# A change to a kernel

A Trainium2 kernel in Tile. Each change is traced through the code before it is run; then its result is given, and at the end why.

## The inputs

From the reference program:

~~~python
D_MODEL = 2048
BATCH = 1
SEQ = 256
DEPTH = 2
N_MIXERS = 2
ATT_GROUPS = ((128, 1), (512, 4), (2048, 16))
N_GROUPS = len(ATT_GROUPS)
HEAD_DIM = 128
HEADS_PER_GROUP = D_MODEL // HEAD_DIM
ATT_WIDTH = HEADS_PER_GROUP * HEAD_DIM
A_IN_COLS = 3 * N_GROUPS * ATT_WIDTH + ATT_WIDTH
BLOCK = 128
N_BUCKETS = 32
MAX_DISTANCE = 2048
CONV_WIDTH = 31
CONV_CH = D_MODEL
B_IN_COLS = 3 * CONV_CH
EPS = 1e-6
N_A = (DEPTH + 1) // 2
N_B = DEPTH // 2
kernel_name = "hybrid_dilated_attn_conformer_conv"
_drawn_inputs = setup_inputs
def setup_inputs(seed: int = 0) -> dict:
    key = jax.random.key(seed)
    ks = jax.random.split(key, 16)
    f32 = jnp.float32
    nrm = lambda k, shape, scale: jax.random.normal(k, shape, f32) * scale
    return {
        "x": nrm(ks[0], (BATCH, SEQ, D_MODEL), 1.0),
        "norm_g": 1.0 + nrm(ks[1], (DEPTH, D_MODEL), 0.02),
        "rel_bias": nrm(ks[2], (N_BUCKETS, N_GROUPS * HEADS_PER_GROUP), 0.3),
        "a_w_in": nrm(ks[3], (N_A, D_MODEL, A_IN_COLS), D_MODEL ** -0.5),
        "a_q_gain": 1.0 + nrm(ks[4], (N_A, N_GROUPS, HEAD_DIM), 0.02),
        "a_k_gain": 1.0 + nrm(ks[5], (N_A, N_GROUPS, HEAD_DIM), 0.02),
        "a_w_out": nrm(ks[6], (N_A, ATT_WIDTH, D_MODEL), ATT_WIDTH ** -0.5),
        "b_w_in": nrm(ks[7], (N_B, D_MODEL, B_IN_COLS), D_MODEL ** -0.5),
        "b_b_in": nrm(ks[8], (N_B, B_IN_COLS), 0.02),
        "b_conv_w": nrm(ks[9], (N_B, CONV_WIDTH, CONV_CH), CONV_WIDTH ** -0.5),
        "b_conv_b": nrm(ks[10], (N_B, CONV_CH), 0.02),
        "b_ln_g": 1.0 + nrm(ks[11], (N_B, CONV_CH), 0.02),
        "b_ln_b": nrm(ks[12], (N_B, CONV_CH), 0.02),
        "b_w_out": nrm(ks[13], (N_B, CONV_CH, D_MODEL), CONV_CH ** -0.5),
        "b_b_out": nrm(ks[14], (N_B, D_MODEL), 0.02),
    }
def setup_inputs(seed=0):
    import zlib
    import numpy as np
    out = dict(_drawn_inputs(seed))
    spreads = {}
    factors = {'norm_g': 4.993,
     'a_q_gain': 8.0,
     'a_k_gain': 8.0,
     'b_b_in': 5.621,
     'b_conv_b': 11.226,
     'b_ln_g': 28.649,
     'b_ln_b': 28.76,
     'b_b_out': 23.864}
    for name, (base, spread) in spreads.items():
        noise = np.random.default_rng([zlib.crc32(name.encode()), seed]).standard_normal(out[name].shape)
        drawn = base * np.exp(spread * noise) if base else spread * noise
        out[name] = __import__('jax').numpy.asarray(drawn.astype(out[name].dtype))
    for name, factor in factors.items():
        out[name] = (out[name] * factor).astype(out[name].dtype)
    return out
~~~

## The kernel

This version passes the check below.

~~~python
import math
from contextlib import ExitStack
import numpy as np
import concourse.bass as bass
import concourse.tile as tile
from concourse import mybir
from concourse.masks import make_identity
from concourse._compat import with_exitstack
F32 = mybir.dt.float32
F32R = mybir.dt.float32r
AF = mybir.ActivationFunctionType
ALU = mybir.AluOpType
AX = mybir.AxisListType
P = 128
D = 2048
S = 256
KT = D // P
NH = 16
NG = 3
DILATION = (1, 4, 16)
WINDOW = (128, 512, 2048)
NSET = 8
CG = 5
TAPS = 31
EPS = 1e-6
NEG = -1.0e30
N_BUCKETS = 32
MAX_DISTANCE = 2048
V_G0, V_G1, V_QG, V_KG, V_BIN = 0, 16, 32, 35, 38
V_CB, V_LG, V_LB, V_BO, V_CW = 86, 102, 118, 134, 150
V_N = V_CW + KT * TAPS
V_HEAD = V_BIN
@with_exitstack
def hybrid_kernel(ctx: ExitStack, tc: tile.TileContext, x_perm, x_nat, vecs, rel, onehot, maskrow,
                  w_in, w_out, v_in, v_out, out):
    nc = tc.nc
    cpool = ctx.enter_context(tc.tile_pool(name="cpool", bufs=1))
    wpool = ctx.enter_context(tc.tile_pool(name="wpool", bufs=5))
    bpool = ctx.enter_context(tc.tile_pool(name="bpool", bufs=1))
    dram = ctx.enter_context(tc.tile_pool(name="dram", bufs=1, space=bass.MemoryType.DRAM))
    psum = ctx.enter_context(tc.tile_pool(name="psum", bufs=1, space=bass.MemoryType.PSUM))
    ctx.enter_context(tc.manual_schedule())
    def bank(tag, name, bufs):
        return psum.tile([P, 512], F32, tag=tag, name=name, bufs=bufs)
    def acc_tile(name):
        return bank("acc", name, 4)
    def t_tile(name):
        return bank("t", name, 2)
    N_A = NSET * CG * 8
    N_WO = N_A + 2 * KT
    N_VI = N_WO + 6 * KT
    N_ALL = N_VI + 2 * KT
    LEAD = 3
    steps = {}
    def at(n, fn, *args):
        steps.setdefault(n, []).append((fn, args))
    units, z_next = [], 0
    for j in range(KT):
        units += [2 * j, 2 * j + 1]
        if j % 2 and j > 2:
            units.append(32 + z_next)
            z_next += 1
    units += [32 + j for j in range(z_next, KT)]
    def source(n):
        if n < N_A:
            return w_in[n]
        if n < N_WO:
            return w_out[n - N_A]
        if n < N_VI:
            return v_in[2 * units[(n - N_WO) // 2] + (n - N_WO) % 2]
        return v_out[n - N_VI]
    def low_engine(n):
        if n < N_WO + 6:
            return nc.gpsimd if N_A + 3 <= n < N_A + 16 else nc.vector
        if n < N_VI - 3:
            return nc.gpsimd
        return nc.vector if n % 3 == 0 else nc.gpsimd
    staged = {}
    def stage(n, parts=1):
        raw = wpool.tile([P, 1024], F32, tag="raw", name=f"raw{n}")
        hi = wpool.tile([P, 1024], F32R, tag="hi", name=f"hi{n}")
        lo = wpool.tile([P, 1024], F32R, tag="lo", name=f"lo{n}")
        for p in range(parts):
            sl = slice(p * 1024 // parts, (p + 1) * 1024 // parts)
            nc.sync.dma_start(raw[:, sl], source(n)[:, sl])
            nc.scalar.copy(hi[:, sl], raw[:, sl])
            low_engine(n).tensor_tensor(lo[:, sl], raw[:, sl], hi[:, sl].bitcast(F32), op=ALU.subtract)
        staged[n] = hi, lo
    vec = cpool.tile([P, V_N], F32, name="vec")
    ident = cpool.tile([P, P], F32, name="ident")
    ones = cpool.tile([P, 1], F32, name="ones")
    nhalf = cpool.tile([P, 4], F32, name="nhalf")
    nc.gpsimd.memset(ones, 1.0)
    nc.gpsimd.memset(nhalf, -0.5)
    def rsqrt_mean(dst, src, count, n):
        nc.gpsimd.tensor_scalar(dst, src, 1.0 / count, EPS, op0=ALU.mult, op1=ALU.add)
        nc.gpsimd.tensor_tensor(dst, dst, nhalf[:, :n], op=ALU.pow)
    xh = bpool.tile([P, KT, S], F32R, tag="xh", name="xh")
    xl = bpool.tile([P, KT, S], F32R, tag="xl", name="xl")
    yh = bpool.tile([P, NH, S], F32R, tag="yh", name="yh")
    yl = bpool.tile([P, NH, S], F32R, tag="yl", name="yl")
    ph1 = ExitStack()
    apool = ph1.enter_context(tc.tile_pool(name="apool", bufs=1))
    r0 = cpool.tile([P, 2], F32, name="r0")
    nr0 = cpool.tile([P, 2], F32, name="nr0")
    gqk = cpool.tile([P, NG], F32, name="gqk")
    ssx = apool.tile([P, S], F32, name="ssx")
    def load_x(c):
        xr = apool.tile([P, 2, S], F32, tag=("sc", "pr")[c % 2], name=f"xr{c}", bufs=2)
        if c == 0:
            nc.sync.dma_start(xr[:, 0:1], x_perm[:, 0:1, :])
            nc.sync.dma_start(vec[:, :V_HEAD], vecs[:, :V_HEAD])
        else:
            nc.sync.dma_start(xr, x_perm[:, c * 2:(c + 1) * 2, :])
        for i in range(2):
            k = c * 2 + i
            if k == 1:
                stage(0, 2)
                nc.sync.dma_start(xr[:, 1:2], x_perm[:, 1:2, :])
            g0 = vec[:, V_G0 + k:V_G0 + k + 1]
            nc.scalar.activation(xh[:, k, :], xr[:, i, :], AF.Copy, scale=g0)
            nc.vector.scalar_tensor_tensor(xl[:, k, :], xr[:, i, :], g0, xh[:, k, :].bitcast(F32),
                                           op0=ALU.mult, op1=ALU.subtract)
        sq = apool.tile([P, 2, S], F32, tag="sq", name=f"xsq{c}", bufs=2)
        nc.gpsimd.tensor_tensor(sq, xr, xr, op=ALU.mult)
        if c == 0:
            nc.gpsimd.tensor_tensor(ssx, sq[:, 0], sq[:, 1], op=ALU.add)
        else:
            nc.gpsimd.tensor_tensor(sq[:, 0], sq[:, 0], sq[:, 1], op=ALU.add)
            nc.gpsimd.tensor_tensor(ssx, ssx, sq[:, 0], op=ALU.add)
    def warm_up():
        ps = t_tile("ps_warm")
        for i in range(16):
            nc.tensor.transpose(ps[:, (i % 4) * P:(i % 4 + 1) * P], ident, ident)
        e = cpool.tile([P, 4], F32, name="e_warm")
        nc.scalar.activation(e, nhalf, AF.Exp)
    def token_sums(ps, c0, src):
        for b in range(2):
            nc.tensor.matmul(ps[:, c0 + b:c0 + b + 1], lhsT=src[:, b * P:(b + 1) * P], rhs=ones, start=True, stop=True)
    def first_norm():
        ps = t_tile("ps_r0")
        token_sums(ps, 0, ssx)
        st = cpool.tile([P, 2], F32, name="st_r0")
        nc.vector.tensor_copy(st, ps[:, :2])
        rsqrt_mean(r0, st, D, 2)
        nc.gpsimd.tensor_scalar(nr0, r0, -1.0, 0.0, op0=ALU.mult, op1=ALU.add)
        nc.vector.scalar_tensor_tensor(gqk, vec[:, V_QG:V_QG + NG], P ** -0.5, vec[:, V_KG:V_KG + NG],
                                       op0=ALU.mult, op1=ALU.mult)
        nc.sync.dma_start(vec[:, V_HEAD:], vecs[:, V_HEAD:])
    btab = dram.tile([NH, 4096], F32, name="btab")
    brow = {}
    def bias_load(f):
        if f == 0:
            brow["rb"] = apool.tile([N_BUCKETS, NG * NH], F32, name="rb")
            nc.sync.dma_start(brow["rb"], rel)
            brow["oh"] = apool.tile([N_BUCKETS, 1024], F32, tag="bt", name="oh", bufs=2)
            brow["row"] = apool.tile([NH, 1024], F32, tag="bt", name="row", bufs=2)
            brow["oh_r"] = apool.tile([N_BUCKETS, 1024], F32R, tag="pp", name="oh_r", bufs=1)
        nc.sync.dma_start(brow["oh"], onehot[:, f * 1024:(f + 1) * 1024])
        nc.sync.dma_start(brow["row"], bass.AP(tensor=maskrow.tensor, offset=maskrow.offset + f * 1024,
                                               ap=[[0, NH], [1, 1024]]))
    def bias_split(f):
        if f == 0:
            brow["hi"] = apool.tile([N_BUCKETS, NG * NH], F32R, name="rb_hi")
            brow["lo"] = apool.tile([N_BUCKETS, NG * NH], F32R, name="rb_lo")
            nc.scalar.copy(brow["hi"], brow["rb"])
            nc.vector.tensor_tensor(brow["lo"], brow["rb"], brow["hi"].bitcast(F32), op=ALU.subtract)
        nc.scalar.copy(brow["oh_r"], brow["oh"])
    def bias_rows(f, half):
        ps = t_tile(f"ps_b{f}_{half}")
        for g, c0, c1 in (((0, 0, 512),), ((1, 0, 256), (2, 256, 512)))[half]:
            for i, part in enumerate(("hi", "lo")):
                nc.tensor.matmul(ps[:NH, c0:c1], lhsT=brow[part][:, g * NH:(g + 1) * NH],
                                 rhs=brow["oh_r"][:, half * 512 + c0:half * 512 + c1], start=i == 0, stop=i == 1)
        row = brow["row"][:, half * 512:(half + 1) * 512]
        nc.vector.tensor_tensor(row, ps[:NH, :], row, op=ALU.add)
    def bias_store(f):
        nc.sync.dma_start(btab[:, f * 1024:(f + 1) * 1024], brow["row"])
    for f in range(4):
        at(8 + 6 * f, bias_load, f)
        at(10 + 6 * f, bias_split, f)
        at(11 + 6 * f, bias_rows, f, 0)
        at(12 + 6 * f, bias_rows, f, 1)
        at(13 + 6 * f, bias_store, f)
    biases = {}
    def load_bias(head):
        bt = apool.tile([P, 2, 512], F32, tag="bt", name=f"bt{head}", bufs=2)
        base = btab[:, :]
        for f in range(4):
            src = bass.AP(tensor=base.tensor, offset=base.offset + head * 4096 + f * 1024,
                          ap=[[1, 64], [128, 8], [1, 64]])
            p0 = (f % 2) * 64
            nc.sync.dma_start(bt[p0:p0 + 64, f // 2, :].rearrange("p (s i) -> p s i", s=8), src)
        biases[head] = bt
    acc_a = {}
    def project(n):
        hi, lo = staged.pop(n)
        cg, kc = divmod(n, 8)
        if kc == 0:
            acc_a[cg] = [acc_tile(f"acc{cg}_{b}") for b in range(2)]
        acc = acc_a[cg]
        for i in range(2):
            k = kc * 2 + i
            wh, wl = hi[:, i * 512:(i + 1) * 512], lo[:, i * 512:(i + 1) * 512]
            for b in range(2):
                sl = slice(b * P, (b + 1) * P)
                nc.tensor.matmul(acc[b], lhsT=xh[:, k, sl], rhs=wh, start=k == 0, stop=False)
                nc.tensor.matmul(acc[b], lhsT=xl[:, k, sl], rhs=wh, start=False, stop=False)
                nc.tensor.matmul(acc[b], lhsT=xh[:, k, sl], rhs=wl, start=False, stop=k == KT - 1)
    class Set:
        pass
    sets = [Set() for _ in range(NSET)]
    for hs in range(NSET):
        sets[hs].qk, sets[hs].qn, sets[hs].rq, sets[hs].pq, sets[hs].pp = {}, {}, {}, {}, {}
        sets[hs].hs = hs
    def qk_sums(hs, g):
        acc = acc_a[hs * CG + g]
        for b in range(2):
            n = f"{hs}_{g}_{b}"
            sq = apool.tile([P, 4, P], F32, tag="sq", name=f"sq{n}", bufs=2)
            nc.scalar.activation(sq, acc[b].rearrange("p (c d) -> p c d", c=4), AF.Square, scale=r0[:, b:b + 1])
            ss = apool.tile([P, 4], F32, tag="ss", name=f"ss{n}", bufs=2)
            nc.vector.tensor_reduce(ss, sq, op=ALU.add, axis=AX.X)
            rq = apool.tile([P, 4], F32, tag="rq", name=f"rq{n}", bufs=2)
            rsqrt_mean(rq, ss, P, 4)
            nc.gpsimd.tensor_scalar(rq, rq, r0[:, b:b + 1], 0.0, op0=ALU.mult, op1=ALU.add)
            sets[hs].rq[g, b] = rq
    def qk_norm(hs, g):
        acc = acc_a.pop(hs * CG + g)
        for b in range(2):
            qn = apool.tile([P, 4, P], F32, tag="qn", name=f"qn{hs}_{g}_{b}", bufs=2)
            nc.vector.tensor_tensor(qn, acc[b].rearrange("p (c d) -> p c d", c=4),
                                    sets[hs].rq[g, b][:, :, None].to_broadcast([P, 4, P]), op=ALU.mult)
            sets[hs].qn[g, b] = qn
    def qk_turn(hs, g, b):
        ps = t_tile(f"psq{hs}_{g}_{b}").rearrange("p (c d) -> p c d", c=4)
        qn = sets[hs].qn.pop((g, b))
        for c in range(4):
            nc.tensor.transpose(ps[:, c, :], qn[:, c, :], ident)
        sets[hs].pq[g, b] = ps
    def qk_split(hs, g, b):
        if b == 0:
            sets[hs].qk[g] = apool.tile([P, 4, 2, S], F32R, tag="qk", name=f"qk{hs}_{g}", bufs=3)
        qk = sets[hs].qk[g]
        ps = sets[hs].pq.pop((g, b))
        sl = slice(b * P, (b + 1) * P)
        qh, ql, kh, kl = qk[:, 0:2, 0, sl], qk[:, 0:2, 1, sl], qk[:, 2:4, 0, sl], qk[:, 2:4, 1, sl]
        nc.scalar.copy(qh, ps[:, 0:2])
        nc.scalar.activation(kh, ps[:, 2:4], AF.Copy, scale=gqk[:, g:g + 1])
        nc.vector.tensor_tensor(ql, ps[:, 0:2], qh.bitcast(F32), op=ALU.subtract)
        nc.vector.scalar_tensor_tensor(kl, ps[:, 2:4], gqk[:, g:g + 1], kh.bitcast(F32), op0=ALU.mult, op1=ALU.subtract)
    def v_split(hs, part, width):
        acc = acc_a[hs * CG + 3 + part]
        out_ = []
        for b in range(2):
            vh = apool.tile([P, width], F32R, tag=f"vh{part}", name=f"vh{hs}_{part}_{b}", bufs=2)
            vl = apool.tile([P, width], F32R, tag=f"vl{part}", name=f"vl{hs}_{part}_{b}", bufs=2)
            nc.scalar.activation(vh, acc[b][:, :width], AF.Copy, scale=r0[:, b:b + 1])
            nc.vector.scalar_tensor_tensor(vl, acc[b][:, :width], r0[:, b:b + 1], vh.bitcast(F32),
                                           op0=ALU.mult, op1=ALU.subtract)
            out_.append((vh, vl))
        if part == 0:
            sets[hs].v01 = out_
        else:
            sets[hs].v2 = out_
    def z_take(hs):
        acc = acc_a.pop(hs * CG + 4)
        sets[hs].zs = []
        for b in range(2):
            zs = apool.tile([P, S], F32, tag="zs", name=f"zs{hs}_{b}", bufs=2)
            nc.scalar.activation(zs, acc[b][:, 256:512], AF.Copy, scale=r0[:, b:b + 1])
            sets[hs].zs.append(zs)
    def z_gate(hs, b):
        zs = sets[hs].zs[b]
        e = apool.tile([P, S], F32, tag="e", name=f"e{hs}_{b}", bufs=2)
        nc.scalar.activation(e, zs, AF.Exp, scale=-1.0)
        nc.vector.tensor_scalar(e, e, 1.0, None, op0=ALU.add)
        nc.vector.reciprocal(e, e)
        nc.vector.tensor_tensor(zs, zs, e, op=ALU.mult)
    class Unit:
        pass
    def scores(u):
        sl = slice(u.b * P, (u.b + 1) * P)
        u.ps = bank("s", f"s{u.n}", 1)
        u.py = t_tile(f"sy{u.n}").rearrange("p (g c k) -> p g c k", g=2, c=2)
        q, k = u.set.qk[0][:, u.h], u.set.qk[0][:, 2 + u.h]
        for n, (i, j) in enumerate(((0, 0), (0, 1), (1, 0))):
            nc.tensor.matmul(u.ps[:, :S], lhsT=q[:, i, sl], rhs=k[:, j, :], start=n == 0, stop=n == 2)
        for g in range(2):
            q, k = u.set.qk[1 + g][:, u.h], u.set.qk[1 + g][:, 2 + u.h]
            nc.tensor.matmul(u.py[:, g], lhsT=q[:, 0, sl], rhs=k[:, :, sl], start=True, stop=False, skip_group_check=True)
            nc.tensor.matmul(u.py[:, g, 0, :], lhsT=q[:, 1, sl], rhs=k[:, 0, sl], start=False, stop=True,
                             skip_group_check=True)
    def softmax(u):
        sc = apool.tile([P, 512], F32, tag="sc", name=f"sc{u.n}", bufs=2)
        u.m = apool.tile([P, 4], F32, tag="m", name=f"m{u.n}", bufs=4)
        bias = biases[u.head][:, u.b, :].rearrange("p (s i) -> p s i", s=8)[:, :, ::-1]
        s8 = sc.rearrange("p (s i) -> p s i", s=8)
        s4 = sc[:, S:].rearrange("p (g k) -> p g k", g=2)
        nc.vector.tensor_tensor(s8[:, 0:4], u.ps[:, :S].rearrange("p (s i) -> p s i", s=4), bias[:, 0:4], op=ALU.add)
        nc.vector.tensor_tensor(s8[:, 4:8].rearrange("p (g s) i -> p g s i", g=2),
                                u.py[:, :, 0, :].rearrange("p g (s i) -> p g s i", s=2),
                                bias[:, 4:8].rearrange("p (g s) i -> p g s i", g=2), op=ALU.add)
        nc.vector.tensor_tensor(s4, s4, u.py[:, :, 1, :], op=ALU.add)
        nc.vector.tensor_reduce(u.m[:, 1:2], sc, op=ALU.max, axis=AX.X, negate=True)
        u.pr = apool.tile([P, 4, P], F32, tag="pr", name=f"pr{u.n}", bufs=2)
        nc.scalar.activation(u.pr.rearrange("p a b -> p (a b)"), sc, AF.Exp, bias=u.m[:, 1:2], accum_out=u.m[:, 2:3])
    def weigh(u):
        nc.vector.reciprocal(u.m[:, 3:4], u.m[:, 2:3])
        pr = u.pr.rearrange("p a b -> p (a b)")
        nc.gpsimd.tensor_scalar(pr, pr, u.m[:, 3:4], 0.0, op0=ALU.mult, op1=ALU.add)
    def turn(u):
        u.pt = t_tile(f"pt{u.n}").rearrange("p (c q) -> p c q", c=4)
        for c in range(4):
            nc.tensor.transpose(u.pt[:, c, :], u.pr[:, c, :], ident)
    def split(u):
        if u.b == 0:
            u.set.pp[u.h] = apool.tile([P, 4, 4, P], F32R, tag="pp", name=f"pp{u.n}", bufs=1)
        pp = u.set.pp[u.h]
        hi, lo = pp[:, :, 1 + u.b, :], pp[:, :, 3 * u.b, :]
        nc.scalar.copy(hi, u.pt)
        nc.vector.tensor_tensor(lo, u.pt, hi.bitcast(F32), op=ALU.subtract)
    def values(st, h):
        pp, v01, v2 = st.pp.pop(h), st.v01, st.v2
        st.po = bank("o", f"o{st.hs}_{h}", 1)
        po = st.po
        cs = slice(h * P, (h + 1) * P)
        for i in range(2):
            vh, vl = v01[i]
            for n, (w, m) in enumerate(((vh, pp[:, i, 1:3, :]), (vh, pp[:, i, 0:4:3, :]), (vl, pp[:, i, 1:3, :]))):
                nc.tensor.matmul(po[:, P:3 * P], lhsT=w[:, cs], rhs=m, start=i == 0 and n == 0, stop=False,
                                 skip_group_check=True)
        for b in range(2):
            q0 = (1 + b) * P
            for i, ((vh, vl), col) in enumerate(((v01[b], 2 + h), (v2[b], h))):
                cs = slice(col * P, (col + 1) * P)
                nc.tensor.matmul(po[:, 2 * b * P:2 * (b + 1) * P], lhsT=vh[:, cs], rhs=pp[:, 2 + i, 2 * b:2 * b + 2, :],
                                 start=False, stop=False, skip_group_check=True)
                nc.tensor.matmul(po[:, q0:q0 + P], lhsT=vl[:, cs], rhs=pp[:, 2 + i, 1 + b, :],
                                 start=False, stop=i == 1, skip_group_check=True)
    def gated(st, h):
        po = st.po.rearrange("p (c q) -> p c q", c=4)
        xs = apool.tile([P, 2, P], F32, tag="xs", name=f"xs{st.hs}_{h}", bufs=1)
        st.y = apool.tile([P, 2, P], F32, tag="y", name=f"y{st.hs}_{h}", bufs=2)
        nc.scalar.copy(xs, po[:, 0:4:3, :])
        nc.vector.tensor_tensor(st.y, po[:, 1:3, :], xs, op=ALU.add)
        nc.vector.tensor_tensor(st.y, st.y, st.gz[:, h, :, :], op=ALU.mult)
    def y_split(st, h):
        head = 2 * st.hs + h
        src = st.y.rearrange("p b (f i) -> p (b f) i", f=2)
        hi = yh[:, head, :].rearrange("p (i f) -> p f i", f=4)
        lo = yl[:, head, :].rearrange("p (i f) -> p f i", f=4)
        nc.scalar.copy(hi, src)
        nc.vector.tensor_tensor(lo, src, hi.bitcast(F32), op=ALU.subtract)
    def z_turn(hs):
        ps = bank("o", f"pz{hs}", 1) if hs == NSET - 1 else t_tile(f"pz{hs}")
        sets[hs].pz = ps.rearrange("p (h b q) -> p h b q", h=2, b=2)
        for h in range(2):
            for b in range(2):
                nc.tensor.transpose(sets[hs].pz[:, h, b, :], sets[hs].zs[b][:, h * P:(h + 1) * P], ident)
    def z_put(hs):
        sets[hs].gz = apool.tile([P, 2, 2, P], F32, tag="gz", name=f"gz{hs}", bufs=1)
        nc.scalar.copy(sets[hs].gz, sets[hs].pz)
    for hs in range(NSET):
        n0 = hs * CG * 8
        last = hs == NSET - 1
        for h in range(2):
            at(n0 + 34 + 2 * h, load_bias, 2 * hs + h)
        for g in range(NG):
            e = n0 + g * 8 + 7
            if e == 7:
                at(e + 1, first_norm)
                at(e + 2, qk_sums, hs, g)
            else:
                at(e + 1, qk_sums, hs, g)
            at(e + 3, qk_norm, hs, g)
            late = 2 * (hs > 0 and g == 0)
            at(e + late + 4, qk_turn, hs, g, 0)
            at(e + late + 5, qk_split, hs, g, 0)
            at(e + 3 * late // 2 + 5, qk_turn, hs, g, 1)
            at(e + 3 * late // 2 + 6, qk_split, hs, g, 1)
        at(n0 + 32, v_split, hs, 0, 512)
        e = n0 + 39
        at(e + 1 - last, v_split, hs, 1, 256)
        at(e + 1 - last, z_take, hs)
        at(e + 2 + last, z_gate, hs, 0)
        at(e + 3 + 2 * last, z_gate, hs, 1)
        for i in range(4):
            u = Unit()
            u.set, u.h, u.b, u.head, u.n = sets[hs], i // 2, i % 2, 2 * hs + i // 2, f"{hs}_{i}"
            t = e + 1 + 2 * i if last else e + 3 + 3 * i
            for dt, fn in ((0, scores), (1, softmax), (2, weigh), (3, turn), (4, split)):
                at(t + dt, fn, u)
            if u.b == 1:
                at(t + 5, values, sets[hs], u.h)
                at(t + 6, gated, sets[hs], u.h)
                at(t + 7, y_split, sets[hs], u.h)
        at(e + 4 + 2 * last, z_turn, hs)
        at(e + 5 + 2 * last, z_put, hs)
    oacc = {}
    def project_out(n, n0, mh, ml, tag):
        hi, lo = staged.pop(n)
        m = n - n0
        if m < KT:
            if m == 0:
                oacc["w"] = [acc_tile(f"{tag}w{i}") for i in range(4)]
            for ct in range(8):
                acc = oacc["w"][ct // 2][:, (ct % 2) * S:(ct % 2 + 1) * S]
                wh, wl = hi[:, ct * P:(ct + 1) * P], lo[:, ct * P:(ct + 1) * P]
                nc.tensor.matmul(acc, lhsT=wh, rhs=mh[:, m, :], start=m == 0 and ct % 2 == 0, stop=False,
                                 skip_group_check=True)
                nc.tensor.matmul(acc, lhsT=wh, rhs=ml[:, m, :], start=False, stop=False, skip_group_check=True)
                nc.tensor.matmul(acc, lhsT=wl, rhs=mh[:, m, :], start=False, stop=m == KT - 1, skip_group_check=True)
                oacc[ct] = acc
        else:
            ct, half = 8 + (m - KT) // 2, m % 2
            if half == 0:
                oacc[ct] = acc_tile(f"{tag}{ct}")[:, :S]
            products(oacc[ct], hi, lo, half, mh, ml)
    def products(acc, hi, lo, half, mh, ml):
        for i in range(8):
            k = half * 8 + i
            wh, wl = hi[:, i * P:(i + 1) * P], lo[:, i * P:(i + 1) * P]
            nc.tensor.matmul(acc, lhsT=wh, rhs=mh[:, k, :], start=k == 0, stop=False)
            nc.tensor.matmul(acc, lhsT=wh, rhs=ml[:, k, :], start=False, stop=False)
            nc.tensor.matmul(acc, lhsT=wl, rhs=mh[:, k, :], start=False, stop=k == KT - 1)
    f = Set()
    def load_residual():
        f.x1 = bpool.tile([P, KT, S], F32, tag="xh", name="x1")
        for q in range(4):
            at(N_A + 1 + 2 * q, nc.sync.dma_start, f.x1[:, q * 4:(q + 1) * 4, :], x_nat[:, q * 4:(q + 1) * 4, :])
    def open_second():
        ph1.close()
        f.pool = ctx.enter_context(tc.tile_pool(name="fpool", bufs=1))
        f.hh = f.pool.tile([P, KT, S], F32R, name="hh")
        f.hl = f.pool.tile([P, KT, S], F32R, name="hl")
        f.gate = f.pool.tile([P, KT, S], F32, name="gate")
        f.d = bpool.tile([P, KT, S], F32, tag="xl", name="d")
        f.ss1 = f.pool.tile([P, S], F32, name="ss1")
        f.r1 = f.pool.tile([P, S], F32, name="r1")
        f.mu = f.pool.tile([P, S], F32, name="mu")
        f.usum = f.pool.tile([P, S], F32, name="usum")
        f.dsum = f.pool.tile([P, S], F32, name="dsum")
        f.qsum = f.pool.tile([P, S], F32, name="qsum")
    def residual(ct):
        nc.vector.tensor_tensor(f.x1[:, ct, :], oacc.pop(ct), f.x1[:, ct, :], op=ALU.add)
    def square_sum(ct):
        if ct == 0:
            nc.scalar.activation(f.ss1, f.x1[:, ct, :], AF.Square)
            return
        sq = f.pool.tile([P, S], F32, tag="sq1", name=f"sq1_{ct}", bufs=2)
        nc.scalar.activation(sq, f.x1[:, ct, :], AF.Square)
        (nc.vector if ct == KT - 1 else nc.gpsimd).tensor_tensor(f.ss1, f.ss1, sq, op=ALU.add)
    def h_split(ct):
        g1 = vec[:, V_G1 + ct:V_G1 + ct + 1]
        nc.scalar.activation(f.hh[:, ct, :], f.x1[:, ct, :], AF.Copy, scale=g1)
        nc.vector.scalar_tensor_tensor(f.hl[:, ct, :], f.x1[:, ct, :], g1, f.hh[:, ct, :].bitcast(F32),
                                       op0=ALU.mult, op1=ALU.subtract)
    at(N_A, load_residual)
    at(N_A + 14, open_second)
    for ct in range(KT):
        if ct < 8:
            at(N_A + KT - 1, residual, ct)
            at(N_A + KT + ct // 2, h_split, ct)
            at(N_A + KT + ct // 2, square_sum, ct)
        else:
            e = N_A + KT + 2 * (ct - 8) + 1
            at(e, residual, ct)
            at(e, h_split, ct)
            at(e, square_sum, ct)
    def spread(ps, c0, col):
        for b in range(2):
            nc.tensor.matmul(ps[:, c0 + b * P:c0 + (b + 1) * P], lhsT=col[:, b:b + 1].to_broadcast([P, P]), rhs=ident,
                             start=True, stop=True)
    def r1_sums():
        f.ps = acc_tile("ps_r1")
        token_sums(f.ps, 0, f.ss1)
        st = f.pool.tile([P, 2], F32, name="st_r1")
        nc.vector.tensor_copy(st, f.ps[:, :2])
        f.rc = f.pool.tile([P, 2], F32, name="rc_r1")
        rsqrt_mean(f.rc, st, D, 2)
    def r1_spread():
        spread(f.ps, S, f.rc)
        nc.scalar.copy(f.r1, f.ps[:, S:2 * S])
    at(N_WO, r1_sums)
    at(N_WO + 1, r1_spread)
    bacc_ = {}
    def project_b(n):
        hi, lo = staged.pop(n)
        i, half = divmod(n - N_WO, 2)
        if half == 0:
            bacc_[units[i]] = acc_tile(f"b{units[i]}")[:, :S]
        products(bacc_[units[i]], hi, lo, half, f.hh, f.hl)
    line = []
    HALF_J = 6
    clock = [0.0]
    def busy(us):
        clock[0] += us
    def run_line(now):
        clock[0] = max(clock[0], now)
        while line and clock[0] < now + 2.64:
            cost, fn, args = line.pop(0)[1:]
            fn(*args)
            busy(cost)
    def glu_gate(j):
        f.tg = f.pool.tile([P, S], F32, tag="tg", name=f"tg{j}", bufs=2)
        nc.vector.tensor_tensor(f.tg, bacc_.pop(2 * j + 1), f.r1, op=ALU.mult)
        bg = V_BIN + 16 + j
        nc.scalar.activation(f.tg, f.tg, AF.Sigmoid, bias=vec[:, bg:bg + 1])
        busy(0.34)
    def glu_value(j):
        f.ta = f.pool.tile([P, S], F32, tag="ta", name=f"ta{j}", bufs=2)
        nc.vector.tensor_tensor(f.ta, bacc_.pop(2 * j), f.r1, op=ALU.mult)
        busy(0.34)
    def glu(j):
        u = f.pool.tile([P, TAPS - 1 + S], F32, tag="u", name=f"u{j}", bufs=3)
        nc.gpsimd.memset(u[:, :TAPS - 1], 0.0)
        nc.vector.scalar_tensor_tensor(u[:, TAPS - 1:], f.ta, vec[:, V_BIN + j:V_BIN + j + 1], f.tg,
                                       op0=ALU.add, op1=ALU.mult)
        busy(0.4)
        if j == 0:
            conv_line(j, u)
        else:
            at(f.n + 1, conv_line, j, u)
    def conv_line(j, u):
        c = []
        cw = V_CW + j * TAPS
        before = [i for i, x in enumerate(line) if x[0] == ("merge", j - 2)]
        first = (("first", j), 0.0, conv_first, (j, u, cw, c))
        if before:
            line.insert(before[0] + 1, first)
        else:
            conv_first(j, u, cw, c)
        for t in range(2, TAPS):
            line.append((("tap", j), 0.4, conv_tap, (u, cw, c, t)))
        line.append((("merge", j), 0.7, conv_merge, (j, c)))
    def conv_first(j, u, cw, c):
        tags = (("s", "o"), ("t", "t"))[j % 2]
        c += [bank(tags[i], f"c{j}_{i}", 2 if tags[i] == "t" else 1)[:, :S] for i in range(2)]
        nc.scalar.activation(c[0], u[:, 0:S], AF.Identity, scale=vec[:, cw:cw + 1], bias=vec[:, V_CB + j:V_CB + j + 1])
        nc.scalar.activation(c[1], u[:, 1:1 + S], AF.Copy, scale=vec[:, cw + 1:cw + 2])
    def conv_tap(u, cw, c, t):
        nc.vector.scalar_tensor_tensor(c[t % 2], u[:, t:t + S], vec[:, cw + t:cw + t + 1], c[t % 2],
                                       op0=ALU.mult, op1=ALU.add)
    def conv_merge(j, c):
        half = f.pool.tile([P, S], F32, tag="half", name=f"half{j}", bufs=2)
        if j <= HALF_J:
            nc.scalar.copy(half, c[1])
        else:
            nc.vector.tensor_tensor(half, c[1], f.mu, op=ALU.subtract)
        nc.vector.tensor_tensor(f.d[:, j, :], c[0], half, op=ALU.add)
        if j == 0:
            nc.gpsimd.tensor_copy(f.usum, f.d[:, 0, :])
        elif j < HALF_J:
            nc.gpsimd.tensor_tensor(f.usum, f.usum, f.d[:, j, :], op=ALU.add)
            if j == HALF_J - 1:
                at(f.n + 2, mid_sums)
                at(f.n + 4, mid_spread)
        elif j == HALF_J:
            nc.vector.tensor_tensor(f.d[:, :j + 1, :], f.d[:, :j + 1, :], f.mu[:, None, :].to_broadcast([P, j + 1, S]),
                                    op=ALU.subtract)
            busy(2.2)
            at(f.n + 1, gather, 0)
            at(f.n + 2, gather, j)
            for i in range(1, j):
                at(f.n + 2 + 3 * i, gather, i)
        else:
            gather(j)
            if j == KT - 1:
                at(f.n + 1, ln_sums)
    def mid_sums():
        f.ps = acc_tile("ps_mid")
        token_sums(f.ps, 0, f.usum)
        f.mc = f.pool.tile([P, 2], F32, name="mc")
        nc.vector.tensor_scalar(f.mc, f.ps[:, :2], 1.0 / (HALF_J * P), None, op0=ALU.mult)
    def mid_spread():
        spread(f.ps, S, f.mc)
        nc.scalar.copy(f.mu, f.ps[:, S:2 * S])
    def gather(j):
        d = f.d[:, j, :]
        eng = nc.vector if j == KT - 1 else nc.gpsimd
        if j == 0:
            nc.scalar.activation(f.qsum, d, AF.Square)
            return
        sq = f.pool.tile([P, S], F32, tag="sq1", name=f"lsq{j}", bufs=2)
        nc.scalar.activation(sq, d, AF.Square)
        eng.tensor_tensor(f.qsum, f.qsum, sq, op=ALU.add)
        if j == HALF_J:
            nc.gpsimd.tensor_copy(f.dsum, d)
        elif j > HALF_J:
            eng.tensor_tensor(f.dsum, f.dsum, d, op=ALU.add)
    def ln_sums():
        f.ps = acc_tile("ps_ln")
        token_sums(f.ps, 0, f.dsum)
        token_sums(f.ps, 2, f.qsum)
        st = f.pool.tile([P, 4], F32, name="st_ln")
        nc.vector.tensor_scalar(st, f.ps[:, :4], 1.0 / D, None, op0=ALU.mult)
        vv = f.pool.tile([P, 2], F32, name="vv")
        nc.vector.tensor_tensor(vv, st[:, :2], st[:, :2], op=ALU.mult)
        nc.vector.tensor_tensor(vv, st[:, 2:4], vv, op=ALU.subtract)
        f.rn = f.pool.tile([P, 4], F32, name="rn")
        rsqrt_mean(f.rn[:, :2], vv, 1, 2)
        nc.vector.scalar_tensor_tensor(f.rn[:, 2:4], st[:, :2], -1.0, f.rn[:, :2], op0=ALU.mult, op1=ALU.mult)
        at(f.n + 2, ln_spread)
    def ln_spread():
        ps = t_tile("ps_rn")
        spread(ps, 0, f.rn[:, 0:2])
        spread(ps, S, f.rn[:, 2:4])
        f.rnb = f.pool.tile([P, 2, S], F32, name="rnb")
        nc.scalar.copy(f.rnb.rearrange("p a b -> p (a b)"), ps)
        f.bh = bpool.tile([P, KT, S], F32R, tag="yh", name="bh")
        f.bl = bpool.tile([P, KT, S], F32R, tag="yl", name="bl")
        for q in range(KT // 2):
            t = max(f.n + 1 + q, N_VI + 2 * q - 8)
            for dt, fn in enumerate((norm, norm_silu, norm_gate, norm_high, norm_low)):
                at(t + dt, fn, q)
    def norm(q):
        js = slice(2 * q, 2 * q + 2)
        uq = f.d[:, js, :]
        for i in range(2):
            nc.vector.tensor_tensor(uq, uq, f.rnb[:, i:i + 1, :].to_broadcast([P, 2, S]), op=(ALU.mult, ALU.add)[i])
    def norm_silu(q):
        for j in (2 * q, 2 * q + 1):
            nc.scalar.activation(f.d[:, j, :], f.d[:, j, :], AF.Silu, scale=vec[:, V_LG + j:V_LG + j + 1],
                                 bias=vec[:, V_LB + j:V_LB + j + 1])
    def norm_gate(q):
        js = slice(2 * q, 2 * q + 2)
        nc.vector.tensor_tensor(f.d[:, js, :], f.d[:, js, :], f.gate[:, js, :], op=ALU.mult)
    def norm_high(q):
        js = slice(2 * q, 2 * q + 2)
        nc.scalar.copy(f.bh[:, js, :], f.d[:, js, :])
    def norm_low(q):
        js = slice(2 * q, 2 * q + 2)
        nc.vector.tensor_tensor(f.bl[:, js, :], f.d[:, js, :], f.bh[:, js, :].bitcast(F32), op=ALU.subtract)
    def z_scale(j):
        nc.vector.tensor_tensor(f.gate[:, j, :], bacc_.pop(32 + j), f.r1, op=ALU.mult)
        busy(0.34)
    def z_silu(j):
        nc.scalar.activation(f.gate[:, j, :], f.gate[:, j, :], AF.Silu, bias=vec[:, V_BIN + 32 + j:V_BIN + 33 + j])
    def add_bias(j):
        nc.scalar.activation(f.x1[:, j, :], f.x1[:, j, :], AF.Identity, bias=vec[:, V_BO + j:V_BO + j + 1])
    glu_end = 0
    for i, un in enumerate(units):
        e = N_WO + 2 * i + 1
        if un >= 32:
            at(e + (i < len(units) - 1), z_scale, un - 32)
        elif un % 2 == 0:
            at(e + 1, glu_value, un // 2)
        else:
            late = 0 if un == 1 else 1
            at(e + late, glu_gate, un // 2)
            at(e + late + 1, glu, un // 2)
            glu_end = e + late + 1
    for i, un in enumerate(units):
        e = N_WO + 2 * i + 1
        if un >= 32:
            j = un - 32
            at(max(e + 2, glu_end + 2 + j // 2), z_silu, j)
    for j in range(KT):
        at(N_WO + 12 + 3 * j, add_bias, j)
    def store(ct):
        o = f.pool.tile([P, S], F32, tag="ob", name=f"ob{ct}", bufs=8)
        nc.vector.tensor_tensor(o, oacc.pop(ct), f.x1[:, ct, :], op=ALU.add)
        if ct == KT - 1:
            nc.sync.dma_start(out[ct], o)
        else:
            at(f.n + 1, nc.sync.dma_start, out[ct], o)
    for ct in range(KT):
        if ct < 8:
            at(N_VI + KT - 1, store, ct)
        else:
            at(N_VI + KT + 2 * (ct - 8) + 1, store, ct)
    make_identity(nc, ident)
    warm_up()
    load_x(0)
    for n in range(1, LEAD):
        load_x(n)
        stage(n)
    for n in range(N_ALL):
        f.n = n
        if n + LEAD < N_ALL:
            if n + LEAD < 8:
                load_x(n + LEAD)
            stage(n + LEAD)
        if n < N_A:
            project(n)
        elif n < N_WO:
            project_out(n, N_A, yh, yl, "wo")
        elif n < N_VI:
            project_b(n)
        else:
            project_out(n, N_VI, f.bh, f.bl, "vo")
        for fn, args in steps.pop(n, ()):
            fn(*args)
        if N_WO <= n:
            run_line(2.64 * (n - N_WO))
def _bucket(dist):
    half = N_BUCKETS // 2
    d = np.maximum(dist, 1).astype(np.float32)
    ratio = np.log(d / np.float32(half)).astype(np.float32) / np.float32(math.log(MAX_DISTANCE / half))
    large = half + (ratio * np.float32(N_BUCKETS - half)).astype(np.int32)
    return np.where(dist < half, dist, np.minimum(large, N_BUCKETS - 1))
def _bias_constants():
    onehot = np.zeros((N_BUCKETS, 4, 8, 128), np.float32)
    mask = np.full((4, 8, 128), NEG, np.float32)
    for f in range(4):
        for s in range(8):
            g = 0 if s < 4 else 1 if s < 6 else 2
            fk = s if s < 4 else 2 * (f // 2) + s % 2
            dil, win = DILATION[g], WINDOW[g]
            for j in range(127):
                dist = 4 * (j - 63) + f - fk
                if dist >= 0 and dist % dil == 0 and dist <= win:
                    mask[f, s, j] = 0.0
                    onehot[int(_bucket(np.array(dist))), f, s, j] = 1.0
    return onehot.reshape(N_BUCKETS, 4096), mask.reshape(1, 4096)
def _tiles(w):
    c = w.shape[1] // P
    return w.reshape(2, 8, P, c, P).transpose(3, 0, 2, 1, 4).reshape(c, 2, P, 1024)
def _out_chunks(w):
    rows = w[:, :1024].reshape(KT, P, 1024)
    return np.concatenate([rows, _tiles(w[:, 1024:]).reshape(KT, P, 1024)])
def kernel(**inputs):
    import concourse.bacc as _bacc
    import concourse.tile as _tile
    from concourse.bass_utils import run_bass_kernel_spmd as _run
    a = {k: np.asarray(v) for k, v in inputs.items()}
    x = a["x"][0]
    arrays = {}
    arrays["x_perm"] = x.reshape(64, 4, KT, P).transpose(3, 2, 1, 0).reshape(P, KT, S)
    arrays["x_nat"] = x.reshape(S, KT, P).transpose(2, 1, 0)
    def cols(v):
        return v.reshape(-1, P).T
    arrays["vecs"] = np.concatenate([
        cols(a["norm_g"][0]), cols(a["norm_g"][1]), a["a_q_gain"][0].T, a["a_k_gain"][0].T,
        cols(a["b_b_in"][0]), cols(a["b_conv_b"][0]), cols(a["b_ln_g"][0]), cols(a["b_ln_b"][0]),
        cols(a["b_b_out"][0]),
        a["b_conv_w"][0].reshape(TAPS, KT, P).transpose(2, 1, 0).reshape(P, KT * TAPS)], axis=1)
    arrays["rel"] = a["rel_bias"]
    arrays["onehot"], arrays["maskrow"] = _bias_constants()
    w = a["a_w_in"][0].reshape(D, 10, NSET, 2 * P)
    order = [0, 1, 3, 4, 6, 7, 2, 5, 8, 9]
    w = np.stack([w[:, o] for o in order], axis=2)
    w = w.reshape(8, 2, P, NSET, CG, 512).transpose(3, 4, 0, 2, 1, 5)
    arrays["w_in"] = w.reshape(NSET * CG * 8, P, 1024)
    arrays["w_out"] = _out_chunks(a["a_w_out"][0])
    vi = a["b_w_in"][0].reshape(D, 3, KT, P)
    ag = vi[:, :2].transpose(0, 2, 1, 3).reshape(D, 2 * D)
    arrays["v_in"] = _tiles(np.concatenate([ag, vi[:, 2].reshape(D, D)], axis=1)).reshape(96, P, 1024)
    arrays["v_out"] = _out_chunks(a["b_w_out"][0])
    arrays = {k: np.ascontiguousarray(v) for k, v in arrays.items()}
    nc = _bacc.Bacc("TRN2", target_bir_lowering=False, num_devices=1)
    args = [nc.dram_tensor(k, v.shape, mybir.dt.from_np(v.dtype), kind="ExternalInput").ap() for k, v in arrays.items()]
    args.append(nc.dram_tensor("out_t", (KT, P, S), F32, kind="ExternalOutput").ap())
    with _tile.TileContext(nc) as tc:
        hybrid_kernel(tc, *args)
    r = _run(nc, [arrays], core_ids=[0])
    got = np.asarray(r.results[0]["out_t"])
    return np.ascontiguousarray(got.reshape(D, S).T)[None]
~~~

## The check

Each version is built for the chip and then run in the instruction-level simulator with its race detector on. The run must end, and the outputs must be finite and agree with the reference within bounds. A version can fail by a data race, a semaphore race, a deadlock, NaN or inf, wrong values, a read of memory that it has not written, or a refusal by the build. The simulator fills memory that was never written with NaN and refuses most reads of bytes that still belong to an earlier tile. Tile gives a tile its slot at its first write; tiles of one tag take their slots in the order in which the code first writes them, while other ready work may be reordered; a deadlock over slots is found when the kernel is built. The race detector takes semaphore waits and drains, with what follows from them, as order. Queue order serves between TensorE's matmuls and transposes, except in the row-tile case below; on another engine it does not order a compute instruction's write after an earlier compute instruction's read, whatever the distance. It also counts as data races, when nothing orders them, two engines on one PSUM bank and 32-partition quadrant, reads included; two matmuls from different row tiles of one tiling mode into one bank and quadrant; and two Pool instructions in which different Q7 cores both read or both write the same 16 partitions, the cores being counted from each operand's start partition. A wait on an engine's compute instruction covers its earlier compute instructions. Most reads of SBUF or PSUM bytes last written under another tensor's name are refused, padding included.

## Change 1, to the kernel above

~~~diff
--- before.py
+++ after.py
@@ -57,7 +57,7 @@
     units, z_next = [], 0
     for j in range(KT):
         units += [2 * j, 2 * j + 1]
-        if j % 2 and j > 2:
+        if j % 2 == 0 and j > 1:
             units.append(32 + z_next)
             z_next += 1
     units += [32 + j for j in range(z_next, KT)]
@@ -563,7 +563,7 @@
             at(f.n + 1, gather, 0)
             at(f.n + 2, gather, j)
             for i in range(1, j):
-                at(f.n + 2 + 3 * i, gather, i)
+                at(f.n + 2 + 4 * i, gather, i)
         else:
             gather(j)
             if j == KT - 1:
~~~

### Trace

1. The diff, hunk by hunk.
 - Hunk 1 changes which `j` appends a z unit to `units`: odd `j` from 3 becomes even `j` from 2. It touches the `v_in` chunk order, the keys and times of `bacc_` (tag "acc", 4 banks), the times of `glu_*`, `z_scale`, `z_silu` and `conv_line`, `glu_end`, tag "u" (3 slots), and the busy clock.
 - Hunk 2 moves `gather(i)`, i = 1..5, from `f.n + 2 + 3i` to `f.n + 2 + 4i`. It touches `f.qsum`, `f.d` and tag "sq1" (2 slots).

2. Is `units` still complete? j = 2, 4, ..., 14 gives seven z units (32..38), then 39..47. That makes 48 in all, each once. `source` and `project_b` both index `units`, so weights and keys agree. The order is 0..5, 32, 6, 7, 8, 9, 33, 10, ...; unit 31 moves from index 37 to 38, and index 39 is unit 39, as before.

3. Are the acc banks released in time? Steps are counted from N_WO. Index i is first written at 2i. `z_scale` reads it at 2i+2, `glu_value` at 2i+2, `glu_gate` at 2i+2 (un 1 at 2i+1), and unit 47 is read at 95. Index i+4 starts at 2i+8, so its predecessor's reader is already in the code. An extra `mid_sums` tile still leaves room. z unit 32 (index 6) is scaled at 14, long after `r1_spread` at 1.

4. Can `f.ta` or `f.tg` be overwritten before `glu(j)`? With v the index of unit 2j, `glu_value(j)` is at 2v+2 and `glu(j)` at 2v+5 (2v+4 for j = 0); the next value is at 2v+6 or later. No overwrite.

5. `glu(j)` now falls at 4, 9, 13, 19, 23, 29, 33, 39, ..., 73, 79. Does the line starve or lag? One conv costs 29·0.4+0.7 = 12.3.
 - j=0 starts at 10.56 and ends at 23.54. Then the line is empty until `conv_line(1)` at step 10, clock 26.4.
 - j=1 ends at 39.78 in step 14, where `conv_line(2)` is already queued.
 - j=2 ends at 53.16; `conv_line(3)` arrives at step 20 (52.8), so there is no gap.
 - j=4 ends near 80.60; `conv_line(5)` arrives at 79.2. From there the backlog grows.

6. Tag "u": `glu(j)` needs the taps of j-3 emitted. `glu(4)` at 23 follows j=1, done in step 14. `glu(15)` at 79 (208.56) follows j=12, done below 200. No slot cycle. The c banks stay safe since `line.insert(before[0] + 1, first)` puts the first after merge j-2.

7. Is `f.mu` written before its use? Merge 5 pops at 26.4+61.5-0.7+6.08 = 93.28, step 35. So `mid_sums` is at 37 and `mid_spread` at 39. Merge 6 pops at 107.0, in the `run_line` of step 40, after step 39. Closed.

8. The tight place is `bh`. `project_out` at 96 reads `f.bh[:, 0]` before that step's own functions run, so `norm_low(0)` must be at 95 or earlier. That requires merge 15 by step 87, cutoff 88·2.64 = 232.32.
 - Convs: 26.4+15·12.3-0.7 = 210.2, plus 2.2 from merge 6.
 - Glu costs after the restart: 0.74+13·1.08 = 14.78.
 - `z_scale` by step 87: seven early, plus indices 39..42 at 80, 82, 84, 86, so 11·0.34 = 3.74.
 - The sum is 230.92, under 232.32, so the merge pops in step 87. `ln_sums` is at 88, `ln_spread` at 90 and `norm(0)` at 91. `norm_low(0)` is at 95, one step ahead. For q=1, low is at 96 and is needed at 98; for q=7, low is at 106 and is needed at 110.

9. Is the gate ready? `glu_end` is 79, so `z_silu(j)` runs at max(e+2, 81+j//2): 81 for j=0 and 97 for j=15. `norm_gate(0)` is at 93 and `norm_gate(7)` at 104. Each `z_silu` follows its `z_scale`.

10. Hunk 2: merge 6 is at 40. `gather(0)` at 41 writes `f.qsum` and `gather(6)` at 42 creates `f.dsum`; i = 1..5 run at 46, 50, 54, 58, 62. `gather(7)` comes with merge 7 near 46, after `dsum` exists. The last, at 62, precedes `ln_sums` at 88 and `norm` at 91, so each square is of the centred, unnormalised `d`, counted once. Each gather writes and consumes its "sq1" tile at once, so two slots serve. The changed fp32 addition order only moves rounding.

11. No shape, operand, engine or allocation size changes, and Tile orders the moved accesses by its dependency tracking. The riskiest moved access is the read of `f.bh[:, 0]` at 96, closed by `t = max(f.n + 1 + q, N_VI + 2 * q - 8)` with `f.n` = 90, which puts `norm_low(0)` at 95. No fault was found; the forecast is a pass, with the residual risk in the clock arithmetic.

Verdict before the run: it passes the check (chance of passing: 93 in 100).

### Result

The version passed the check.

## Why change 1 passed

A near version read memory that it had not written, or went out of bounds:

~~~text
RuntimeError: Attempt to read data for sbuf tensor bl_13382 (id: 1976) accessed memory that's potentially conflicting with
  - yl_80 (line 101, id: 13)
~~~

From that version to this one:

~~~diff
--- before.py
+++ after.py
@@ -58,5 +58,5 @@
     for j in range(KT):
         units += [2 * j, 2 * j + 1]
-        if j % 2 and j > 0:
+        if j % 2 == 0 and j > 1:
             units.append(32 + z_next)
             z_next += 1
~~~

The tight place is the first read of `bl`. `project_out` at step 96 (steps from N_WO) runs before that step's own functions, so `norm_low` for q = 0 must be emitted by 95. It comes eight steps after merge 15, so that merge must pop by step 87, cutoff 88·2.64 = 232.32.

In this version `j % 2 == 0 and j > 1` puts `conv_line(2)` at step 14, where conv 1 ends, and the line does not idle. Merge 15 pops at 210.2 + 2.2 + 14.78 + 3.74 = 230.92, in step 87.

The near version's `j % 2 and j > 0` puts unit 32 ahead of unit 4. `conv_line(2)` slips to step 16 and the line idles from 39.38 to 42.24. Merge 15 is then due at 42.24 + 14·12.3 − 0.7 + 2.2 + 13.7 + 3.4 = 233.04, past the cutoff. It pops in step 88, `norm_low` lands at 96 after the read, and `norm_high` at 95 is still in time. That matches the message: `bl` is read while its bytes still belong to `yl`, the earlier tile of tag "yl". The deciding rule is the code's emission order; the check's refusal of another tile's bytes exposes it.

On a chip. No chip run of this version is shown, and a pass in the simulator leaves that open.

The trace in hindsight. The forecast was right. Step 8 decided it, and its sum recounts to 230.92 against 232.32, a margin of 1.40. Steps 5 and 7 also recount: no idle gap after step 10, merge 5 in step 35 and merge 6 in step 40. Step 8 names only `f.bh[:, 0]` as the read at 96, but its bound on `norm_low` covers `bl`, the tile the near version failed on; `bh` is written a step earlier. The pass settles the doubt left in step 11 about the clock arithmetic in the simulator.

To carry over. When a change reorders units that feed a queue paced by a simulated clock, recompute where the queue idles and the step of its last item, then compare the last derived write, here the low part, with the first read emitted in program order.
